# A change to a kernel

A Trainium2 kernel in Tile for eight cores. Each change is traced through the code before it is run; then its result is given, and at the end why.

## The inputs

From the reference program:

~~~python
D_MODEL = 2048
BATCH = 1
SEQ = 512
DEPTH = 2
N_MIXERS = 2
NORM_EPS = 1e-6
ATT_HEADS = 16
ATT_HEAD_DIM = 128
ATT_WIDTH = ATT_HEADS * ATT_HEAD_DIM
IDX_HEADS = 16
IDX_HEAD_DIM = 64
TOPK_MAX = 256
Q_BLOCK = 128
A_IN = 4 * ATT_WIDTH + IDX_HEADS * IDX_HEAD_DIM + IDX_HEAD_DIM + IDX_HEADS
REL_BUCKETS = 32
REL_MAX_DIST = 128
SSM_EXPAND = 2
SSM_INNER = SSM_EXPAND * D_MODEL
SSM_HEAD_DIM = 64
SSM_HEADS = SSM_INNER // SSM_HEAD_DIM
SSM_GROUPS = 8
SSM_STATE = 128
SSM_CONV = 4
SSM_CHUNK = 128
SSM_CONV_CH = SSM_INNER + 2 * SSM_GROUPS * SSM_STATE
B_IN = SSM_INNER + SSM_CONV_CH + SSM_HEADS
N_A_LAYERS = (DEPTH + N_MIXERS - 1) // N_MIXERS
N_B_LAYERS = DEPTH // N_MIXERS
kernel_name = "hybrid_dsa_ssd_interleaved"
_drawn_inputs = setup_float32
def setup_float32(seed: int = 0) -> dict:
    key = jax.random.key(0)
    ks = jax.random.split(key, 16)
    f32 = jnp.float32
    x = jax.random.normal(ks[0], (BATCH, SEQ, D_MODEL), f32)
    norm_w = 1.0 + 0.02 * jax.random.normal(ks[1], (DEPTH, D_MODEL), f32)
    a_w_in = jax.random.normal(ks[2], (N_A_LAYERS, D_MODEL, A_IN), f32) * D_MODEL ** -0.5
    a_w_out = jax.random.normal(ks[3], (N_A_LAYERS, ATT_WIDTH, D_MODEL), f32) * ATT_WIDTH ** -0.5
    rel_bias = 0.5 * jax.random.normal(ks[4], (REL_BUCKETS, ATT_HEADS), f32)
    b_w_in = jax.random.normal(ks[5], (N_B_LAYERS, D_MODEL, B_IN), f32) * D_MODEL ** -0.5
    b_conv_w = jax.random.normal(ks[6], (N_B_LAYERS, SSM_CONV, SSM_CONV_CH), f32) * SSM_CONV ** -0.5
    b_conv_b = 0.01 * jax.random.normal(ks[7], (N_B_LAYERS, SSM_CONV_CH), f32)
    dt0 = jnp.exp(jax.random.uniform(ks[8], (N_B_LAYERS, SSM_HEADS), f32,
                                     math.log(1e-3), math.log(1e-1)))
    b_dt_bias = dt0 + jnp.log(-jnp.expm1(-dt0))
    b_a_log = jnp.log(jax.random.uniform(ks[9], (N_B_LAYERS, SSM_HEADS), f32, 1.0, 16.0))
    b_d = 1.0 + 0.1 * jax.random.normal(ks[10], (N_B_LAYERS, SSM_HEADS), f32)
    b_norm_w = 1.0 + 0.02 * jax.random.normal(ks[11], (N_B_LAYERS, SSM_INNER), f32)
    b_w_out = jax.random.normal(ks[12], (N_B_LAYERS, SSM_INNER, D_MODEL), f32) * SSM_INNER ** -0.5
    final_norm_w = 1.0 + 0.02 * jax.random.normal(ks[13], (D_MODEL,), f32)
    return {"x": x, "norm_w": norm_w, "a_w_in": a_w_in, "a_w_out": a_w_out, "rel_bias": rel_bias,
            "b_w_in": b_w_in, "b_conv_w": b_conv_w, "b_conv_b": b_conv_b, "b_dt_bias": b_dt_bias,
            "b_a_log": b_a_log, "b_d": b_d, "b_norm_w": b_norm_w, "b_w_out": b_w_out,
            "final_norm_w": final_norm_w}
def setup_float32(seed=0):
    import zlib
    import numpy as np
    out = dict(_drawn_inputs(seed))
    spreads = {}
    factors = {'b_conv_b': 5.589, 'b_norm_w': 4.043, 'final_norm_w': 2.774}
    for name, (base, spread) in spreads.items():
        noise = np.random.default_rng([zlib.crc32(name.encode()), seed]).standard_normal(out[name].shape)
        drawn = base * np.exp(spread * noise) if base else spread * noise
        out[name] = __import__('jax').numpy.asarray(drawn.astype(out[name].dtype))
    for name, factor in factors.items():
        out[name] = (out[name] * factor).astype(out[name].dtype)
    return out
def setup_inputs():
    return {k: jnp.asarray(v).astype(jnp.bfloat16) for k, v in setup_float32(0).items()}
~~~

## The kernel

This version passes the check below. Parts that the changes do not touch are left out, as marked.

~~~python
import math
import numpy as np
import ml_dtypes
from concourse import mybir
import concourse.bass as bass
BF = mybir.dt.bfloat16
F32 = mybir.dt.float32
AF = mybir.ActivationFunctionType
ALU = mybir.AluOpType
AX = mybir.AxisListType
NEG = -1e30
EPS = 1e-6
D = 2048
# ... lines 14 to 25 left out
class _InOrder:
    def __init__(self, tc, engine):
        self._tc, self._engine, self._last = tc, engine, None
    def __getattr__(self, name):
        fn = getattr(self._engine, name)
        return lambda *args, **kw: self.chain(fn(*args, **kw))
    def chain(self, ins):
        if self._last is not None:
            self._tc.add_manual_dep(
                ins.ins, self._last,
                mybir.DependencyInfo(mybir.DependencyClass.NoSync, mybir.DependencyReason.DATA),
                reason="program order")
        self._last = ins.ins.name
        return ins
def _tables():
    bf = ml_dtypes.bfloat16
    eye = np.eye(128, dtype=np.float32)
    triu = np.triu(np.ones((128, 128), np.float32))
    q = np.arange(128)[:, None] % 64
    delta = (q == np.arange(64)[None, :]).astype(np.float32)
# ... lines 46 to 49 left out
    onehot = np.zeros((33, 640), np.float32)
    onehot[np.where(n >= 0, bucket, 32), np.arange(640)] = 1.0
    cb = np.concatenate([eye, triu, delta], axis=1).astype(bf)
    row = np.arange(128)[:, None]
    half, i, p = row // 64, row % 64 // 16, row % 16
    u = np.arange(368)[None, :]
    causal = np.where(half * 256 + u <= 128 * i + p + 112, 0.0, NEG).astype(np.float32)
    return cb, onehot.astype(bf), eye, causal
def kernel(tc, ins, outs):
    nc = tc.nc
    G = [list(range(8))]
# ... lines 61 to 66 stand in the diff
    eye_d = nc.inline_tensor(eye_np, name="tab_eye")
    cau_d = nc.inline_tensor(causal_np, name="tab_causal")
    skew_d = nc.dram_tensor("skew_scratch", [2, 128 * 640], BF)
    x_d = ins["x"][0]
    awi = ins["a_w_in"][0]
    bwi = ins["b_w_in"][0]
    def after(ins_from, trig):
        tc.add_manual_dep(
            ins_from.ins, trig.ins.name,
            mybir.DependencyInfo(mybir.DependencyClass.Sync, mybir.DependencyReason.DATA),
            reason="load behind an exchange")
    from contextlib import ExitStack
    st = ExitStack()
    with st:
        P = st.enter_context(tc.sbuf_pool(name="keep", bufs=1))
        PS = st.enter_context(tc.psum_pool(name="psum", bufs=1))
        def acc(name):
            return PS.tile([128, 512], F32, name=name, tag="acc", bufs=4)
        def sm(name):
            return PS.tile([128, 512], F32, name=name, tag="sm", bufs=2)
        def tp(name):
            return PS.tile([128, 1024], BF, name=name, tag="tp", bufs=2)
        def keep(shape, dt, name, bufs=1, tag=None):
            return P.tile(shape, dt, name=name, tag=tag or name, bufs=bufs)
        pa_cm = tc.sbuf_pool(name="phase_a", bufs=1)
        A = pa_cm.__enter__()
        px_cm = tc.sbuf_pool(name="phase_x", bufs=1)
        X = px_cm.__enter__()
        def at(shape, dt, name, tag=None, bufs=1):
            return A.tile(shape, dt, name=name, tag=tag or name, bufs=bufs)
        def xt_(shape, dt, name, tag=None, bufs=1):
            return X.tile(shape, dt, name=name, tag=tag or name, bufs=bufs)
        iq_all = at([128, 8, 64], BF, "iq_all")
        ik_all = at([128, 8, 64], BF, "ik_all")
        mask_all = at([128, 4, 2, 256], BF, "mask_all")
        oA = [keep([128, 8, 258], BF, f"oA{i}") for i in range(4)]
# ... lines 103 to 136 stand in the diff
        vb = at([128, 16 + 256 + 4], BF, "vb")
        onesf = keep([128, 128], F32, "onesf")
        GP.memset(onesf[:], 1.0)
        oneb = keep([128, 128], BF, "oneb")
        nc.vector.memset(oneb[:], 1.0)
        mhalf = keep([128, 4], F32, "mhalf")
        GP.memset(mhalf[:], -0.5)
        def rsqrt_cols(ss, n, width, name):
            t = P.tile([128, 4], F32, name=name + "_m", tag="rs_m", bufs=4)
            GP.tensor_scalar(t[:, 0:n], ss, 1.0 / width, EPS, op0=ALU.mult, op1=ALU.add)
            r = P.tile([128, 4], F32, name=name, tag="rs_r", bufs=16)
            GP.tensor_tensor(out=r[:, 0:n], in0=t[:, 0:n], in1=mhalf[:, 0:n], op=ALU.pow)
            return r
# ... lines 150 to 157 stand in the diff
        for _ in range(10):
            PE.matmul(wps[:].rearrange("p (a b) -> p a b", a=4), lhsT=oneb[:], rhs=oneb[:].unsqueeze(1).to_broadcast([128, 4, 128]), start=True, stop=True)
        Th = at([128, 2, 512], BF, "Th")
        skews = []
        for h in range(2):
            vr = xt_([128, 640], BF, f"vr{h}")
            p1, p2 = acc("vr1"), sm("vr2")
            lw = relb[:, h:h + 1].to_broadcast([33, 128])
            PE.matmul(p1[:], lhsT=lw, rhs=onehot[:, 0:512], start=True, stop=True)
            PE.matmul(p2[:, 0:128], lhsT=lw, rhs=onehot[:, 512:640], start=True, stop=True)
            nc.scalar.activation(vr[:, 0:512], p1[:], AF.Copy)
            nc.scalar.activation(vr[:, 512:640], p2[:, 0:128], AF.Copy)
            skews.append(vr)
        nwp = tp("nwp")
        PE.transpose(nwp[:, 0:16], nw_r[:], idb[0:16, 0:16])
        nw0 = at([128, 16], F32, "nw0")
        nc.vector.tensor_copy(nw0[:], nwp[:, 0:16])
        xT = at([128, 16, 512], BF, "xT")
        ss0 = at([128, 4], F32, "ss0")
        for j in range(4):
            for hf in range(2):
                t = PS.tile([128, 1024], BF, name="xtp", tag="acc", bufs=4)
                for k8 in range(8):
                    k = hf * 8 + k8
                    PE.transpose(t[:, k8 * 128:(k8 + 1) * 128], x_n[j][:, k * 128:(k + 1) * 128], idb)
                js = slice(j * 128, (j + 1) * 128)
                nc.vector.tensor_tensor(
                    out=xT[:, hf * 8:hf * 8 + 5, js], in0=t[:, 0:640].rearrange("p (k t) -> p k t", k=5),
# ... lines 186 to 194 left out
        def send(dst, src, sem, wait=True, **kw):
            inc = cc.remote_dma_broadcast_einops(dst, src, remote_sem=cc.sems[sem], **kw)
            GP.chain(cc.last_trigger)
            if wait:
                cc.wait_inc(cc.sems[sem], inc, acquire=[dst])
            return cc.last_trigger
        st_cc = tc.collective(replica_groups=G, sems=11,
                              shared_outs=[iq_all[:], ik_all[:], mask_all[:]] + [t[:] for t in oA] + [t[:] for t in hA])
        cc = st_cc.__enter__()
        ps = acc("iq_ps")
        for k in range(16):
            PE.matmul(ps[:], lhsT=w_iq[:, k, :], rhs=xT[:, k, :], start=k == 0, stop=k == 15)
        xown = at([128, 16, 2, 4, 16], BF, "xown")
        for e in range(2):
            nc.vector.tensor_copy(xown[:, :, e], xT[:].rearrange("p k (i s t) -> p k i (s t)", i=4, s=8)[:, :, :, bass.ds(pid_v * 16, 16)])
        iqs = at([128, 8, 4, 16], BF, "iqs")
        nc.vector.tensor_copy(iqs[:].rearrange("q s i p -> q i s p"), ps[:].rearrange("q (i s p) -> q i s p", i=4, s=8))
        ps = sm("ik_ps")
        for k in range(16):
            PE.matmul(ps[:, 0:64], lhsT=w_ik[:, k].rearrange("p e c -> p (e c)"), rhs=xown[:, k, 0].rearrange("p i t -> p (i t)"), start=k == 0, stop=k == 15)
        iks = at([128, 64], BF, "iks")
        nc.vector.tensor_copy(iks[:], ps[:, 0:64])
        send(iq_all[:], iqs[:].rearrange("q s i p -> q s (i p)"), 0, rearrange="R q S f -> S q R f")
        trig_iq = send(ik_all[:], iks[:], 10, repeat="R p f -> S p R f")
        ps = sm("iw_ps")
        for k in range(16):
            PE.matmul(ps[:, 0:16], lhsT=xown[:, k].rearrange("p e i t -> p (e i t)"), rhs=w_iw[:, k, :], start=k == 0, stop=k == 15)
        iw = at([128, 8], F32, "iw")
        iwv = ps[:, 0:16].rearrange("q (r e) -> q r e", e=2)
        nc.vector.tensor_copy(iw[0:64, :], iwv[0:64, :, 0])
        nc.vector.tensor_copy(iw[64:128, :], iwv[64:128, :, 1])
        wd = at([128, 8, 64], BF, "wd")
        nc.vector.tensor_tensor(out=wd[:], in0=delta.unsqueeze(1).to_broadcast([128, 8, 64]),
# ... lines 228 to 267 stand in the diff
        def yt(shape, dt, name, tag=None, bufs=1):
            return Y.tile(shape, dt, name=name, tag=tag or name, bufs=bufs)
        rs0 = rsqrt_cols(ss0[:], 4, D, "rs0")
        def proj(w, c, name):
            ps = acc(name)
            for k in range(16):
                PE.matmul(ps[:], lhsT=w[:, k, c * 128:(c + 1) * 128], rhs=xT[:, k, :], start=k == 0, stop=k == 15)
            return ps
        qT = at([128, 2, 512], BF, "qT")
        kT = at([128, 2, 512], BF, "kT")
# ... lines 278 to 296 stand in the diff
        nc.vector.tensor_copy(ikT[:].rearrange("p (i r t) -> p r i t", i=4, r=8), ik_all[:].rearrange("p r (i t) -> p r i t", i=4))
        rel = [yt([128, 512], BF, f"rel{r}", tag="rel", bufs=4) for r in range(8)]
        sc_ps = sm("sc_ps")
        def combine(r):
            for hf in range(2):
                PE.matmul(sc_ps[hf * 64:hf * 64 + 64, 0:256], lhsT=wd[:, r, :], rhs=rel[r][:, hf * 256:hf * 256 + 256], start=r == 0, stop=r == 7)
        for r in range(8):
# ... lines 304 to 312 stand in the diff
        combine(7)
        score = yt([128, 256], F32, "score")
        nc.vector.tensor_tensor(out=score[:], in0=sc_ps[:, 0:256], in1=rrow2[:], op=ALU.mult)
        nc.vector.tensor_tensor(out=score[:], in0=score[:], in1=cau[:, bass.ds(112 - pid_v * 16, 256)], op=ALU.add)
        tcol = tp("tcol")
        for c in range(6):
            PE.transpose(tcol[:, c * 8:(c + 1) * 8], rw[:, c * 128:(c + 1) * 128], idb[0:8, 0:8])
        cols = keep([128, 6, 8], F32, "cols")
        nc.scalar.activation(cols[:], tcol[:, 0:48].rearrange("p (c r) -> p c r", c=6), AF.Copy)
        vf = keep([128, 16 + 256 + 4], F32, "vf")
        nc.scalar.activation(vf[:], vb[:], AF.Copy)
        dtb, fnw, dcol = vf[:, 0:8], vf[:, 16:272], vf[:, 272:276]
        arow = keep([128, 8], F32, "arow")
        nc.scalar.activation(arow[:], vf[:, 8:16], AF.Exp)
        nc.scalar.activation(arow[:], arow[:], AF.Copy, scale=-1.0)
        La = yt([64, 128], F32, "La")
# ... lines 329 to 334 stand in the diff
                src_ = score if r == 0 else work
                nc.vector.max(m8[:], src_[:])
                if r < 15:
# ... lines 338 to 343 stand in the diff
        scaled(qT[:, 0, :], proj(w_q, 0, "q_ps"), 128 ** -0.5)
        rounds(9, 14)
        scaled(qT[:, 1, :], proj(w_q, 1, "q_ps"), 128 ** -0.5)
        rounds(14, 16)
        cand = yt([64, 132], F32, "cand")
        Lav, Lbv = La[:].rearrange("p (r e) -> p e r", e=8), Lb[:].rearrange("p (r e) -> p e r", e=8)
        for e in range(8):
# ... lines 351 to 353 left out
        thr = yt([128, 1], F32, "thr")
        nc.vector.tensor_reduce(out=thr[0:64, :], in_=cand[:, 0:129], axis=AX.X, op=ALU.max)
        nc.vector.tensor_copy(thr[64:128, :], thr[0:64, :])
        msk = yt([128, 256], BF, "msk")
        nc.vector.tensor_scalar(msk[:], score[:], thr[:], NEG, op0=ALU.is_lt, op1=ALU.mult)
        inc = 0
        for hf in range(2):
            inc += cc.remote_dma_broadcast_einops(mask_all[:, :, hf, :], msk[hf * 64:hf * 64 + 64, :], remote_sem=cc.sems[1],
                                                  repeat="R (i p) f -> S (R p) i f", sizes={"i": 4, "p": 16})
# ... lines 363 to 379 stand in the diff
                PE.matmul(ps[:, 0:256], lhsT=xT[:, k, j * 128:(j + 1) * 128], rhs=w_v[:, k, :], start=k == 0, stop=k == 15)
            nc.scalar.activation(v_n[:, j, :], ps[:, 0:256], AF.Copy, scale=rs0[:, j:j + 1])
        def gproj(j):
            ps = acc("g_ps")
            js = slice(j * 128, (j + 1) * 128)
            for c in range(2):
                for k in range(16):
                    PE.matmul(ps[:, c * 128:(c + 1) * 128], lhsT=w_g[:, k, c * 128:(c + 1) * 128], rhs=xT[:, k, js], start=k == 0, stop=k == 15)
            gh = yt([128, 2, 128], F32, "gh", bufs=2)
            th = yt([128, 2, 128], F32, "gth", bufs=2)
            nc.vector.scalar_tensor_tensor(gh[:], ps[:, 0:256].rearrange("p (c t) -> p c t", c=2), 0.5,
                                           rrow[:, js].unsqueeze(1).to_broadcast([128, 2, 128]), op0=ALU.mult, op1=ALU.mult)
            nc.scalar.activation(th[:], gh[:], AF.Tanh)
            nc.vector.scalar_tensor_tensor(sg[:, :, js], th[:], 1.0, gh[:], op0=ALU.add, op1=ALU.mult)
        pns = {}
        def logits(i):
            W = (i + 1) * 128
            ts = slice(i * 128, (i + 1) * 128)
            for h in range(2):
                lg = acc("lg")
                PE.matmul(lg[:, 0:W], lhsT=qT[:, h, ts], rhs=kT[:, h, 0:W], start=True, stop=False)
                PE.matmul(lg[:, 0:W], lhsT=idb, rhs=Th[:, h, 512 - W:512], start=False, stop=i == 0)
                if i:
                    PE.matmul(lg[:, 0:W], lhsT=idb, rhs=mask_all[:, i].rearrange("p h f -> p (h f)")[:, 0:W], start=False, stop=True)
                mx = keep([128, 1], F32, f"mx{i}{h}", tag="mx", bufs=4)
                nc.vector.tensor_reduce(out=mx[:], in_=lg[:, 0:W], axis=AX.X, op=ALU.max, negate=True)
                pr = keep([128, 512], BF, f"pr{i}{h}", tag="pr", bufs=2)
                sm_ = keep([128, 1], F32, f"sme{i}{h}", tag="sme", bufs=4)
# ... lines 408 to 434 left out
        def wout(i):
            ps = acc("wo_ps")
# ... lines 437 to 445 left out
            sq = P.tile([128, 256], BF, name=f"wsq{i}", tag="wsq", bufs=2)
# ... lines 447 to 450 left out
        def wout_fin(i):
            hp, sq, xb = wos[i]
# ... lines 453 to 457 left out
            xt = tp("xbt")
            for j in range(2):
                PE.transpose(xt[:, j * 128:(j + 1) * 128], xb[:, j * 128:(j + 1) * 128], idb)
            nc.scalar.activation(xnat[i][:], xt[:, 0:256], AF.Copy)
# ... lines 462 to 466 left out
        wBz = wB("wBz", pid * 512, 512, trig_o)
# ... lines 468 to 473 left out
        trig_h = cc.last_trigger
# ... lines 475 to 479 left out
        gproj(3)
        logits(3)
        py_cm.__exit__(None, None, None)
        pa_cm.__exit__(None, None, None)
        Bp = st.enter_context(tc.sbuf_pool(name="phase_b", bufs=1, reuse_waits="tile"))
        def bt(shape, dt, name, bufs=2, tag=None):
# ... lines 486 to 492 stand in the diff
        sd = bt([128, 8, 64], F32, "sd", 1)
        T = [dict() for _ in range(4)]
        def gathered_rs(buf, f, width, name):
            s = bt([128, 4], F32, name + "_s", 1)
            nc.vector.tensor_reduce(out=s[:, 0:1], in_=buf[:, :, f:f + 2], axis=AX.XY, op=ALU.add)
            return rsqrt_cols(s[:, 0:1], 1, width, name)
        def group(i, specs, name, mid=None):
            ps = acc(name)
            for c, (w, c0) in enumerate(specs):
                if c == 2 and mid is not None:
                    mid()
                for k in range(16):
# ... lines 505 to 511 stand in the diff
            if i == 0:
                GP.memset(xc[:, :, 0:3], 0.0)
            else:
                GP.tensor_copy(xc[:, :, 0:3], T[i - 1]["xc"][:, :, 128:131])
            pd = sm("dt_ps")
            for k in range(16):
                PE.matmul(pd[:, 0:8], lhsT=hA[i][:, k // 2, (k % 2) * 128:(k % 2 + 1) * 128], rhs=wBd[:, k, :], start=k == 0, stop=k == 15)
            rp = sm("rb_ps")
            row_of(rp[:, 0:128], rs[:, 0:1], f"dg1_{i}")
            rb = t["rb"] = bt([128, 128], F32, "rb")
            nc.scalar.activation(rb[:], rp[:, 0:128], AF.Copy)
            d0 = bt([128, 8], F32, "d0")
            nc.vector.scalar_tensor_tensor(d0[:], pd[:, 0:8], rs[:, 0:1], dtb, op0=ALU.mult, op1=ALU.add)
            dt = t["dt"] = bt([128, 8], F32, "dt")
            nc.scalar.activation(dt[:], d0[:], AF.Softplus)
            dA = bt([128, 8], F32, "dA")
            nc.vector.tensor_tensor(out=dA[:], in0=dt[:], in1=arow[:], op=ALU.mult)
            hi = t["hi"] = bt([128, 8], BF, "hi")
# ... lines 530 to 535 stand in the diff
        def projxx(i):
            xc, rb = T[i]["xc"], T[i]["rb"]
            pg = group(i, [(wBx, c * 128) for c in range(4)], "x_ps")
            nc.vector.tensor_tensor(out=xc[:, 0:4, 3:131], in0=pg[:].rearrange("p (c t) -> p c t", c=4),
                                    in1=rb[:].unsqueeze(1).to_broadcast([128, 4, 128]), op=ALU.mult)
        def projz(i, mid=None):
            t = T[i]
            pg = group(i, [(wBz, c * 128) for c in range(4)], "z_ps", mid)
            zz = bt([128, 4, 128], F32, "zz", 1)
            nc.vector.scalar_tensor_tensor(zz[:], pg[:].rearrange("p (c t) -> p c t", c=4), 0.5,
                                           t["rb"][:].unsqueeze(1).to_broadcast([128, 4, 128]), op0=ALU.mult, op1=ALU.mult)
            thz = bt([128, 4, 128], F32, "thz", tag="thc")
            nc.scalar.activation(thz[:], zz[:], AF.Tanh)
            sz = t["sz"] = bt([128, 4, 128], BF, "sz")
            nc.vector.scalar_tensor_tensor(sz[:], thz[:], 1.0, zz[:], op0=ALU.add, op1=ALU.mult)
        def conv(i):
            t = T[i]
            xc, hi, lo = t["xc"], t["hi"], t["lo"]
            pc = sm("acs_ps")
            PE.matmul(pc[:, 0:8], lhsT=triu, rhs=hi[:], start=True, stop=False)
# ... lines 556 to 562 stand in the diff
                for q, c in enumerate(cs):
                    o_ = ps[:, q * 128:(q + 1) * 128]
                    PE.matmul(o_, lhsT=dcv[:, c, 4, :], rhs=oneb[:], start=True, stop=False)
                    for k in range(4):
                        PE.matmul(o_, lhsT=dcv[:, c, k, :], rhs=xc[:, c, k:k + 128], start=False, stop=k == 3)
                thc = bt([128, 4, 128], F32, "thc")
                pv_ = ps[:, 0:n * 128].rearrange("p (c t) -> p c t", c=n)
                nc.scalar.activation(thc[:, 0:n, :], pv_, AF.Tanh)
                nc.vector.scalar_tensor_tensor(xs[:, cs[0]:cs[-1] + 1, :], thc[:, 0:n, :], 1.0, pv_, op0=ALU.add, op1=ALU.mult)
            E = t["E"] = bt([128, 8, 128], BF, "E", 1)
            Eo = t["Eo"] = bt([128, 8, 128], BF, "Eo", 1)
            cd = t["cd"] = bt([128, 8], F32, "cd")
            for q in range(2):
                R = acc("R_ps")
                for hh in range(4):
                    h = q * 4 + hh
                    o_ = R[:, hh * 128:(hh + 1) * 128]
                    PE.matmul(o_, lhsT=hi[:, h:h + 1].to_broadcast([128, 128]), rhs=triu, start=True, stop=False)
                    PE.matmul(o_, lhsT=lo[:, h:h + 1].to_broadcast([128, 128]), rhs=triu, start=False, stop=True)
                Rv = R[:].rearrange("p (h t) -> p h t", h=4)
# ... lines 583 to 585 left out
                arg = bt([128, 4, 128], F32, "arg", tag="thc")
                nc.vector.tensor_tensor(out=arg[:], in0=Rv, in1=mneg[:].unsqueeze(1).to_broadcast([128, 4, 128]), op=ALU.add)
                for hh in range(4):
                    h = q * 4 + hh
                    nc.scalar.activation(E[:, h, :], arg[:, hh, :], AF.Exp, bias=nacs[:, h:h + 1])
        def turn(i):
            t = T[i]
            xs = t["xs"]
# ... lines 594 to 600 stand in the diff
            PE.matmul(pcb[:, 0:128], lhsT=xs[:, 4, :], rhs=xs[:, 5, :], start=True, stop=True)
            cbm = t["cbm"] = bt([128, 128], BF, "cbm")
            nc.scalar.activation(cbm[:], pcb[:, 0:128], AF.Copy)
        def ssd(i):
            t = T[i]
            xs, E, Eo, xtp, xt, cbm = t["xs"], t["E"], t["Eo"], t["xtp"], t["xt"], t["cbm"]
            Gm = bt([128, 8, 128], BF, "Gm", 1)
            nc.vector.tensor_tensor(out=Gm[:], in0=E[:], in1=cbm[:].unsqueeze(1).to_broadcast([128, 8, 128]), op=ALU.mult)
            if i:
                Ch = bt([128, 8, 128], BF, "Ch", 1)
                nc.vector.tensor_tensor(out=Ch[:], in0=Eo[:], in1=xs[:, 5, :].unsqueeze(1).to_broadcast([128, 8, 128]), op=ALU.mult)
                stb = T[i - 1]["stb"]
            y = acc("y_ps")
            for c in range(4):
                PE.matmul(y[:, c * 128:(c + 1) * 128], lhsT=dsk[:, c, :], rhs=xs[:, c, :], start=c == 0, stop=False)
            for h in range(8):
                o_ = y[(h % 2) * 64:(h % 2 + 1) * 64, (h // 2) * 128:(h // 2 + 1) * 128]
                PE.matmul(o_, lhsT=xt[:, h, :], rhs=Gm[:, h, :], start=False, stop=i == 0 and h > 5)
# ... lines 619 to 630 stand in the diff
                xd = bt([128, 8, 64], BF, "xd", 1)
                GP.tensor_tensor(out=xd[:], in0=xt[:], in1=E[:, :, 127].unsqueeze(2).to_broadcast([128, 8, 64]), op=ALU.mult)
                S = sm("S_ps")
                PE.matmul(S[:], lhsT=Bn[:], rhs=xd[:].rearrange("p h c -> p (h c)"), start=True, stop=True)
                Sv = S[:].rearrange("p (h c) -> p h c", h=8)
                if i == 0:
                    nc.vector.tensor_copy(state[:], Sv)
                else:
                    GP.tensor_tensor(out=sd[:], in0=state[:], in1=t["cd"][:].unsqueeze(2).to_broadcast([128, 8, 64]), op=ALU.mult)
                    nc.vector.tensor_tensor(out=state[:], in0=Sv, in1=sd[:], op=ALU.add)
                stb = t["stb"] = bt([128, 8, 64], BF, "stb")
                nc.scalar.activation(stb[:], state[:], AF.Copy)
        def ssd_fin(i):
            sq, up = T[i]["sq"], T[i]["up"]
            s1 = sm("uss_ps")
# ... lines 646 to 658 stand in the diff
            x2 = bt([128, 256], F32, "x2", 1)
            nc.vector.scalar_tensor_tensor(x2[:], ps[:, 0:256], rs[:, 0:1], xnat[i][:], op0=ALU.mult, op1=ALU.add)
            fp = bt([128, 258], BF, "fp")
            ssf = bt([128, 1], F32, "ssf")
            sqo = bt([128, 256], BF, "sqo", 1)
            nc.scalar.activation(sqo[:], x2[:], AF.Square, accum_out=ssf[:])
            nc.vector.tensor_tensor(out=fp[:, 0:256], in0=x2[:], in1=fnw, op=ALU.mult)
            put_sum(fp, 256, ssf[:])
# ... lines 667 to 681 stand in the diff
        projxx(0)
        pvt(3)
        projz(0, lambda: pv(3))
        wout(2)
# ... lines 686 to 696 stand in the diff
        for i in range(1, 4):
# ... lines 698 to 703 stand in the diff
                projx(i + 1)
                projxx(i + 1)
                ssd(i)
            else:
                out_mm(2, 0, 20)
                turn(3)
                ssd(3)
# ... lines 711 to 720 left out
        st_cc.__exit__(None, None, None)
~~~

## The check

Each version is built for the chip and then run in the instruction-level simulator with its race detector on. The run must end, and the outputs must be finite and agree with the reference within bounds. A version can fail by a data race, a semaphore race, a deadlock, NaN or inf, wrong values, a read of memory that it has not written, or a refusal by the build. The simulator fills memory that was never written with NaN and refuses most reads of bytes that still belong to an earlier tile. Tile gives a tile its slot at its first write; tiles of one tag take their slots in the order in which the code first writes them, while other ready work may be reordered; a deadlock over slots is found when the kernel is built.

## Change 1, to the kernel above

~~~diff
--- before.py
+++ after.py
@@ -61,6 +61,7 @@
     PE = _InOrder(tc, nc.tensor)
     AC = _InOrder(tc, nc.scalar)
     GP = _InOrder(tc, nc.gpsimd)
+    SP = _InOrder(tc, nc.sync)
     cb_np, oh_np, eye_np, causal_np = _tables()
     cb_d = nc.inline_tensor(cb_np, name="tab_cb")
     oh_d = nc.inline_tensor(oh_np, name="tab_oh")
@@ -103,34 +104,35 @@
         hA = [keep([128, 8, 258], BF, f"hA{i}") for i in range(4)]
         x_n = [xt_([128, 2048], BF, f"x_n{j}") for j in range(4)]
         cb = keep([128, 320], BF, "cb")
-        nc.sync.dma_start(out=cb[:], in_=cb_d[:, :])
+        SP.dma_start(out=cb[:], in_=cb_d[:, :])
+        idb, triu, delta = cb[:, 0:128], cb[:, 128:256], cb[:, 256:320]
+        SP.dma_start(out=x_n[0][:], in_=x_d[0:128, :])
         relb = xt_([33, 2], BF, "relb")
         nc.vector.memset(relb[:], NEG)
-        nc.sync.dma_start(out=relb[0:32, :], in_=ins["rel_bias"][:, :])
+        SP.dma_start(out=relb[0:32, :], in_=ins["rel_bias"][:, :])
         onehot = xt_([33, 640], BF, "onehot")
-        nc.sync.dma_start(out=onehot[:], in_=oh_d[:, :])
+        SP.dma_start(out=onehot[:], in_=oh_d[:, :])
         nw_r = xt_([16, 128], BF, "nw_r")
-        nc.sync.dma_start(out=nw_r[:], in_=ins["norm_w"][0].rearrange("(k p) -> k p", p=128))
-        for j in range(4):
-            nc.sync.dma_start(out=x_n[j][:], in_=x_d[j * 128:(j + 1) * 128, :])
-        idb, triu, delta = cb[:, 0:128], cb[:, 128:256], cb[:, 256:320]
+        SP.dma_start(out=nw_r[:], in_=ins["norm_w"][0].rearrange("(k p) -> k p", p=128))
+        for j in range(1, 4):
+            SP.dma_start(out=x_n[j][:], in_=x_d[j * 128:(j + 1) * 128, :])
         pid = nc.sync.partition_id()
         pid_v = nc.vector.partition_id()
         w_iq = xt_([128, 16, 128], BF, "w_iq")
-        nc.sync.dma_start(out=w_iq[:], in_=awi[:, bass.ds(pid * 128 + 8192, 128)].rearrange("(k p) c -> p k c", p=128))
+        SP.dma_start(out=w_iq[:], in_=awi[:, bass.ds(pid * 128 + 8192, 128)].rearrange("(k p) c -> p k c", p=128))
         w_ik = at([128, 16, 2, 64], BF, "w_ik")
-        nc.sync.dma_start(out=w_ik[:, :, 0, :], in_=awi[:, 9216:9280].rearrange("(k p) c -> p k c", p=128))
+        SP.dma_start(out=w_ik[:, :, 0, :], in_=awi[:, 9216:9280].rearrange("(k p) c -> p k c", p=128))
         w_iw = at([128, 16, 16], BF, "w_iw")
-        nc.sync.dma_start(out=w_iw[:], in_=awi[:, 9280:9296].rearrange("(k p) c -> p k c", p=128))
-        idf = keep([128, 128], F32, "idf")
-        nc.sync.dma_start(out=idf[:], in_=eye_d[:, :])
-        cau = at([128, 368], F32, "cau")
-        nc.sync.dma_start(out=cau[:], in_=cau_d[:, :])
+        SP.dma_start(out=w_iw[:], in_=awi[:, 9280:9296].rearrange("(k p) c -> p k c", p=128))
         def wA(name, sec):
             t = at([128, 16, 256], BF, name, tag="wA", bufs=3)
-            d = nc.sync.dma_start(out=t[:], in_=awi[:, bass.ds(pid * 256 + sec * 2048, 256)].rearrange("(k p) c -> p k c", p=128))
+            d = SP.dma_start(out=t[:], in_=awi[:, bass.ds(pid * 256 + sec * 2048, 256)].rearrange("(k p) c -> p k c", p=128))
             return t, d
         w_k, _ = wA("w_k", 1)
+        idf = keep([128, 128], F32, "idf")
+        SP.dma_start(out=idf[:], in_=eye_d[:, :])
+        cau = at([128, 368], F32, "cau")
+        SP.dma_start(out=cau[:], in_=cau_d[:, :])
         rw = at([8, 768], BF, "rw")
         GP.memset(rw[:], 0.0)
         cw_d, cbias_d = ins["b_conv_w"][0], ins["b_conv_b"]
@@ -150,8 +152,8 @@
         def put_sum(dst, f, src):
             nc.vector.tensor_copy(dst[:, f:f + 1], src)
             nc.vector.tensor_tensor(out=dst[:, f + 1:f + 2], in0=src, in1=dst[:, f:f + 1], op=ALU.subtract)
-        def row_of(ps_slice, col, name, eng=None):
-            dg = P.tile([128, 128], F32, name=name, tag="diag", bufs=2)
+        def row_of(ps_slice, col, name, pool=None):
+            dg = (pool or P).tile([128, 128], F32, name=name, tag="diag", bufs=4 if pool else 2)
             nc.vector.tensor_scalar(dg[:], idf[:], col, None, op0=ALU.mult)
             PE.matmul(ps_slice, lhsT=onesf[:], rhs=dg[:], start=True, stop=True)
         wps = acc("warm_ps")
@@ -228,40 +230,42 @@
                                 in1=iw[:].unsqueeze(2).to_broadcast([128, 8, 64]), op=ALU.mult)
         iqd = at([128, 8, 2, 64], BF, "iqd")
         GP.memset(iqd[:], 0.0)
-        for lo, off, n in ((0, pid * 512, 512), (512, pid * 128 + 4096, 128), (640, pid * 128 + 5120, 128)):
-            nc.sync.dma_start(out=rw[0:4, lo:lo + n], in_=cw_d[:, bass.ds(off, n)])
-            nc.sync.dma_start(out=rw[4:5, lo:lo + n], in_=cbias_d[:, bass.ds(off, n)])
-        nc.sync.dma_start(out=rw[5:6, 0:512], in_=ins["b_norm_w"][:, :])
-        nc.sync.dma_start(out=rw[6:7, 0:256], in_=ins["norm_w"][1:2, bass.ds(pid * 256, 256)])
-        for h in range(2):
-            nc.sync.dma_start(out=skew_d[h].rearrange("(p r) -> p r", r=640), in_=skews[h][:])
         w_q, d = wA("w_q", 0)
         after(d, trig_iq)
+        for lo, off, n in ((0, pid * 512, 512), (512, pid * 128 + 4096, 128), (640, pid * 128 + 5120, 128)):
+            SP.dma_start(out=rw[0:4, lo:lo + n], in_=cw_d[:, bass.ds(off, n)])
+            SP.dma_start(out=rw[4:5, lo:lo + n], in_=cbias_d[:, bass.ds(off, n)])
+        SP.dma_start(out=rw[5:6, 0:512], in_=ins["b_norm_w"][:, :])
+        SP.dma_start(out=rw[6:7, 0:256], in_=ins["norm_w"][1:2, bass.ds(pid * 256, 256)])
         w_v, _ = wA("w_v", 2)
         for h in range(2):
-            nc.sync.dma_start(out=Th[:, h, :], in_=skew_d[h, 127:127 + 639 * 128].rearrange("(p r) -> p r", r=639)[:, 0:512])
+            SP.dma_start(out=skew_d[h].rearrange("(p r) -> p r", r=640), in_=skews[h][:])
         with nc.allow_non_contiguous_dma(reason="small vectors"):
-            nc.sync.dma_start(out=vb[:, 0:8], in_=ins["b_dt_bias"][0:1, :].to_broadcast([128, 8]))
-            nc.sync.dma_start(out=vb[:, 8:16], in_=ins["b_a_log"][0:1, :].to_broadcast([128, 8]))
-            nc.sync.dma_start(out=vb[:, 16:272], in_=ins["final_norm_w"][:].unsqueeze(0).to_broadcast([128, 256]))
+            SP.dma_start(out=vb[:, 0:8], in_=ins["b_dt_bias"][0:1, :].to_broadcast([128, 8]))
+            SP.dma_start(out=vb[:, 8:16], in_=ins["b_a_log"][0:1, :].to_broadcast([128, 8]))
+            SP.dma_start(out=vb[:, 16:272], in_=ins["final_norm_w"][:].unsqueeze(0).to_broadcast([128, 256]))
             for e in range(2):
-                nc.sync.dma_start(out=vb[e * 64:(e + 1) * 64, 272:276],
+                SP.dma_start(out=vb[e * 64:(e + 1) * 64, 272:276],
                                   in_=ins["b_d"][0:1, :].rearrange("o (q e) -> o q e", e=2)[:, :, e].to_broadcast([64, 4]))
+        for h in range(2):
+            SP.dma_start(out=Th[:, h, :], in_=skew_d[h, 127:127 + 639 * 128].rearrange("(p r) -> p r", r=639)[:, 0:512])
         xo = keep([128, 4, 256], BF, "xo")
-        nc.sync.dma_start(out=xo[:], in_=x_d[:, bass.ds(pid * 256, 256)].rearrange("(j p) c -> p j c", p=128))
+        SP.dma_start(out=xo[:], in_=x_d[:, bass.ds(pid * 256, 256)].rearrange("(j p) c -> p j c", p=128))
         def wB(name, off, n, trig=None):
             t = keep([128, 16, n], BF, name)
             half = 8 if n >= 256 else 16
             for k0 in range(0, 16, half):
-                d = nc.sync.dma_start(out=t[:, k0:k0 + half, :], in_=bwi[k0 * 128:(k0 + half) * 128, bass.ds(off, n)].rearrange("(k p) c -> p k c", p=128))
+                d = SP.dma_start(out=t[:, k0:k0 + half, :], in_=bwi[k0 * 128:(k0 + half) * 128, bass.ds(off, n)].rearrange("(k p) c -> p k c", p=128))
                 if trig is not None:
                     after(d, trig)
             return t
         wo = keep([128, 16, 256], BF, "wo")
-        nc.sync.dma_start(out=wo[:], in_=ins["a_w_out"][0].rearrange("(k p) c -> p k c", p=128))
+        SP.dma_start(out=wo[:], in_=ins["a_w_out"][0].rearrange("(k p) c -> p k c", p=128))
+        w_g, _ = wA("w_g", 3)
         wBx = wB("wBx", pid * 512 + 4096, 512)
-        w_g, _ = wA("w_g", 3)
         wBB = wB("wBB", pid * 128 + 8192, 128)
+        wBC = wB("wBC", pid * 128 + 9216, 128)
+        wBd = wB("wBd", pid * 8 + 10240, 8)
         px_cm.__exit__(None, None, None)
         py_cm = tc.sbuf_pool(name="phase_y", bufs=1, reuse_waits="tile")
         Y = py_cm.__enter__()
@@ -278,19 +282,20 @@
         sg = keep([128, 2, 512], BF, "sg")
         v_n = keep([128, 4, 256], BF, "v_n")
         def scaled(dst, ps, scale):
-            tmp = yt([128, 512], F32, "ptmp", bufs=2)
-            nc.scalar.activation(tmp[:], ps[:], AF.Copy, scale=scale)
-            GP.tensor_tensor(out=dst, in0=tmp[:], in1=rrow[:], op=ALU.mult)
-        ps_k0 = proj(w_k, 0, "k_ps")
+            nc.vector.scalar_tensor_tensor(dst, ps[:], scale, rrow[:], op0=ALU.mult, op1=ALU.mult)
+        ps_k0 = acc("k_ps")
+        def k0_step(k):
+            PE.matmul(ps_k0[:], lhsT=w_k[:, k, 0:128], rhs=xT[:, k, :], start=k == 0, stop=k == 15)
+        for k in range(8):
+            k0_step(k)
         rrp = sm("rrp")
         for j in range(4):
-            row_of(rrp[:, j * 128:(j + 1) * 128], rs0[:, j:j + 1], f"dg0_{j}")
+            row_of(rrp[:, j * 128:(j + 1) * 128], rs0[:, j:j + 1], f"dg0_{j}", Y)
         rrow = yt([128, 512], F32, "rrow")
-        nc.scalar.activation(rrow[:], rrp[:], AF.Copy)
+        AC.activation(rrow[:], rrp[:], AF.Copy)
         rrow2 = yt([128, 256], F32, "rrow2")
-        nc.vector.tensor_copy(rrow2[0:64, :], rrp[0:64, 0:256])
-        nc.vector.tensor_copy(rrow2[64:128, :], rrp[64:128, 256:512])
-        scaled(kT[:, 0, :], ps_k0, 1.0)
+        for hf in range(2):
+            AC.activation(rrow2[hf * 64:hf * 64 + 64, :], rrp[hf * 64:hf * 64 + 64, hf * 256:hf * 256 + 256], AF.Copy)
         for e in range(2):
             nc.vector.tensor_copy(iqd[e * 64:(e + 1) * 64, :, e, :], iq_all[e * 64:(e + 1) * 64, :, :])
         ikT = at([128, 512], BF, "ikT")
@@ -304,9 +309,10 @@
             ps = acc("dots")
             PE.matmul(ps[:], lhsT=iqd[:, r].rearrange("p e t -> p (e t)"), rhs=ikT[:], start=True, stop=True)
             if r % 2 == 0:
-                nc.scalar.activation(rel[r][:], ps[:], AF.Relu)
+                AC.activation(rel[r][:], ps[:], AF.Relu)
             else:
                 nc.vector.tensor_scalar(rel[r][:], ps[:], 0.0, None, op0=ALU.max)
+            k0_step(8 + r)
             if r >= 2:
                 combine(r - 2)
         combine(6)
@@ -329,6 +335,15 @@
         Lb = yt([64, 136], F32, "Lb")
         GP.memset(Lb[:, 128:136], 3e38)
         work = yt([128, 256], F32, "work")
+        dcv = keep([128, 6, 5, 128], BF, "dcv")
+        dsk = keep([128, 4, 128], BF, "dsk")
+        mneg = keep([128, 128], BF, "mneg")
+        jobs = [lambda: GP.tensor_scalar(mneg[:], triu, 1.0, -NEG, op0=ALU.subtract, op1=ALU.mult)]
+        for c in (4, 5, 0, 1, 2, 3):
+            for k in range(5):
+                jobs.append(lambda c=c, k=k: GP.tensor_scalar(dcv[:, c, k, :], idb, cols[:, c, k:k + 1], 0.5, op0=ALU.mult, op1=ALU.mult))
+        for c in range(4):
+            jobs.append(lambda c=c: GP.tensor_scalar(dsk[:, c, :], idb, dcol[:, c:c + 1], 1.0, op0=ALU.mult, op1=ALU.mult))
         def rounds(r0, r1):
             for r in range(r0, r1):
                 m8 = yt([128, 8], F32, f"m8_{r}", tag="m8", bufs=16)
@@ -338,6 +353,9 @@
                     nc.vector.match_replace(out=work[:], in_to_replace=m8[:], in_values=src_[:], imm_value=-3e38)
                 GP.tensor_copy(La[:, r * 8:r * 8 + 8], m8[0:64, :])
                 GP.tensor_copy(Lb[:, (15 - r) * 8:(16 - r) * 8], m8[64:128, :])
+                for job in jobs[2 * r:2 * r + 2]:
+                    if r < 15:
+                        job()
         rounds(0, 4)
         scaled(kT[:, 1, :], proj(w_k, 1, "k_ps"), 1.0)
         rounds(4, 9)
@@ -363,17 +381,8 @@
             GP.chain(cc.last_trigger)
         trig_m = cc.last_trigger
         cc.wait_inc(cc.sems[1], inc, acquire=[mask_all[:]])
-        dcv = keep([128, 6, 5, 128], BF, "dcv")
-        dsk = keep([128, 4, 128], BF, "dsk")
-        for c in (4, 5, 0, 1, 2, 3):
-            for k in range(5):
-                GP.tensor_scalar(dcv[:, c, k, :], idb, cols[:, c, k:k + 1], 0.5, op0=ALU.mult, op1=ALU.mult)
-        for c in range(4):
-            GP.tensor_scalar(dsk[:, c, :], idb, dcol[:, c:c + 1], 1.0, op0=ALU.mult, op1=ALU.mult)
-        mneg = keep([128, 128], BF, "mneg")
-        GP.tensor_scalar(mneg[:], triu, 1.0, -NEG, op0=ALU.subtract, op1=ALU.mult)
-        wBC = wB("wBC", pid * 128 + 9216, 128, trig_m)
-        wBd = wB("wBd", pid * 8 + 10240, 8, trig_m)
+        for job in jobs[30:]:
+            job()
         def vproj(j):
             ps = acc("v_ps")
             for k in range(16):
@@ -486,7 +495,7 @@
             return Bp.tile(shape, dt, name=name, tag=tag or name, bufs=bufs)
         wob = bt([128, 32, 256], BF, "wob", 1)
         for k0 in range(0, 32, 8):
-            after(nc.sync.dma_start(out=wob[:, k0:k0 + 8, :], in_=ins["b_w_out"][0, k0 * 128:(k0 + 8) * 128, :].rearrange("(k p) c -> p k c", p=128)), trig_h)
+            after(SP.dma_start(out=wob[:, k0:k0 + 8, :], in_=ins["b_w_out"][0, k0 * 128:(k0 + 8) * 128, :].rearrange("(k p) c -> p k c", p=128)), trig_h)
         uA = [bt([128, 8, 514], BF, f"uA{i}", 1) for i in range(4)]
         fA = oA
         state = bt([128, 8, 64], F32, "state", 1)
@@ -505,7 +514,7 @@
                     PE.matmul(ps[:, c * 128:(c + 1) * 128], lhsT=w[:, k, c0:c0 + 128],
                                      rhs=hA[i][:, k // 2, (k % 2) * 128:(k % 2 + 1) * 128], start=k == 0, stop=k == 15)
             return ps
-        def projx(i):
+        def prep(i):
             t = T[i]
             rs = gathered_rs(hA[i], 256, D, f"rs1_{i}")
             xc = t["xc"] = bt([128, 6, 131], BF, "xc")
@@ -530,6 +539,8 @@
             nc.vector.tensor_copy(hi[:], dA[:])
             lo = t["lo"] = bt([128, 8], BF, "lo")
             nc.vector.tensor_tensor(out=lo[:], in0=dA[:], in1=hi[:], op=ALU.subtract)
+        def projx(i):
+            xc, rb = T[i]["xc"], T[i]["rb"]
             pg = group(i, [(wBB, 0), (wBC, 0)], "bc_ps")
             nc.vector.tensor_tensor(out=xc[:, 4:6, 3:131], in0=pg[:, 0:256].rearrange("p (c t) -> p c t", c=2),
                                     in1=rb[:].unsqueeze(1).to_broadcast([128, 2, 128]), op=ALU.mult)
@@ -556,7 +567,7 @@
             PE.matmul(pc[:, 0:8], lhsT=triu, rhs=lo[:], start=False, stop=True)
             nacs = bt([128, 8], F32, "nacs")
             nc.vector.tensor_scalar(nacs[:], pc[:, 0:8], -1.0, None, op0=ALU.mult)
-            xs = t["xs"] = bt([128, 6, 128], BF, "xs")
+            xs = t["xs"] = bt([128, 6, 128], BF, "xs", 1)
             for cs in ((4, 5), (0, 1, 2, 3)):
                 ps = acc("cv_ps")
                 n = len(cs)
@@ -594,7 +605,7 @@
             xtp = t["xtp"] = tp("xs_t")
             for c in range(5):
                 PE.transpose(xtp[:, c * 128:(c + 1) * 128], xs[:, c, :], idb)
-            xt = t["xt"] = bt([128, 8, 64], BF, "xt")
+            xt = t["xt"] = bt([128, 8, 64], BF, "xt", 1)
             nc.vector.tensor_tensor(out=xt[:], in0=xtp[:, 0:512].rearrange("p (h c) -> p h c", h=8),
                                     in1=t["dt"][:].unsqueeze(2).to_broadcast([128, 8, 64]), op=ALU.mult)
             pcb = sm("cb_ps")
@@ -619,12 +630,16 @@
                 if i:
                     PE.matmul(o_, lhsT=stb[:, h, :], rhs=Ch[:, h, :], start=False, stop=h > 5)
             u0 = bt([128, 4, 128], BF, "u0", 1)
-            nc.vector.tensor_tensor(out=u0[:], in0=y[:].rearrange("p (c t) -> p c t", c=4), in1=t["sz"][:], op=ALU.mult)
             sq = t["sq"] = bt([128, 4, 128], BF, "usq", 1)
-            nc.scalar.activation(sq[:], u0[:], AF.Square)
-            up = t["up"] = bt([128, 514], BF, "up")
-            for c in range(4):
-                nc.vector.tensor_scalar(up[:, c * 128:(c + 1) * 128], u0[:, c, :], cols[:, c, 5:6], None, op0=ALU.mult)
+            up = t["up"] = bt([128, 514], BF, "up", 1)
+            yv = y[:].rearrange("p (c t) -> p c t", c=4)
+            for c0, c1 in ((0, 4),) if i < 3 else ((0, 2), (2, 4)):
+                nc.vector.tensor_tensor(out=u0[:, c0:c1], in0=yv[:, c0:c1], in1=t["sz"][:, c0:c1], op=ALU.mult)
+                nc.scalar.activation(sq[:, c0:c1], u0[:, c0:c1], AF.Square)
+                for c in range(c0, c1):
+                    nc.vector.tensor_scalar(up[:, c * 128:(c + 1) * 128], u0[:, c, :], cols[:, c, 5:6], None, op0=ALU.mult)
+                if c1 == 2:
+                    send(uA[i][:, :, 0:256], up[:, 0:256], i, repeat="R p f -> S p R f")
             if i < 3:
                 Bn = bt([128, 128], BF, "Bn")
                 nc.scalar.activation(Bn[:], xtp[:, 512:640], AF.Copy)
@@ -646,13 +661,17 @@
             for c in range(4):
                 PE.matmul(s1[:, 0:1], lhsT=sq[:, c, :], rhs=oneb[:, 0:1], start=c == 0, stop=c == 3)
             put_sum(up, 512, s1[:, 0:1])
-            send(uA[i][:], up[:], i, repeat="R p f -> S p R f")
+            if i < 3:
+                send(uA[i][:], up[:], i, repeat="R p f -> S p R f")
+            else:
+                send(uA[i][:, :, 256:514], up[:, 256:514], 8, repeat="R p f -> S p R f")
         def out_mm(i, k0, k1):
             if k0 == 0:
                 T[i]["ob"] = acc("ob_ps")
             ps = T[i]["ob"]
-            for kt in range(k0, k1):
-                PE.matmul(ps[:, 0:256], lhsT=uA[i][:, kt // 4, (kt % 4) * 128:(kt % 4 + 1) * 128], rhs=wob[:, kt, :], start=kt == 0, stop=kt == 31)
+            for n in range(k0, k1):
+                r, c = n % 16 // 2, n // 16 * 2 + n % 2
+                PE.matmul(ps[:, 0:256], lhsT=uA[i][:, r, c * 128:(c + 1) * 128], rhs=wob[:, r * 4 + c, :], start=n == 0, stop=n == 31)
         def out_b(i):
             rs = gathered_rs(uA[i], 512, 4096, f"rs2_{i}")
             ps = T[i]["ob"]
@@ -667,15 +686,20 @@
             send(fA[i][:], fp[:], 4 + i, repeat="R p f -> S p R f")
         def final(i):
             rs = gathered_rs(fA[i], 256, D, f"rs3_{i}")
-            o = bt([128, 8, 256], BF, "o", 1)
-            a, b = (3, 6) if i == 3 else (0, 8)
-            if a:
-                nc.vector.tensor_scalar(o[:, 0:a, :], fA[i][:, 0:a, 0:256], rs[:, 0:1], None, op0=ALU.mult)
-                GP.tensor_scalar(o[:, b:8, :], fA[i][:, b:8, 0:256], rs[:, 0:1], 1.0, op0=ALU.mult, op1=ALU.mult)
-            nc.scalar.activation(o[:, a:b, :], fA[i][:, a:b, 0:256], AF.Copy, scale=rs[:, 0:1])
-            nc.sync.dma_start(out=outs[0][0, i * 128:(i + 1) * 128, :], in_=o[:].rearrange("p r c -> p (r c)"))
+            o = bt([128, 8, 256], BF, "o")
+            rows = outs[0][0, i * 128:(i + 1) * 128, :].rearrange("t (r c) -> t r c", r=8)
+            if i < 3:
+                nc.scalar.activation(o[:], fA[i][:, :, 0:256], AF.Copy, scale=rs[:, 0:1])
+                SP.dma_start(out=rows, in_=o[:])
+            else:
+                nc.vector.tensor_scalar(o[:, 0:4], fA[i][:, 0:4, 0:256], rs[:, 0:1], None, op0=ALU.mult)
+                SP.dma_start(out=rows[:, 0:4], in_=o[:, 0:4])
+                nc.scalar.activation(o[:, 4:6], fA[i][:, 4:6, 0:256], AF.Copy, scale=rs[:, 0:1])
+                GP.tensor_scalar(o[:, 6:8], fA[i][:, 6:8, 0:256], rs[:, 0:1], 1.0, op0=ALU.mult, op1=ALU.mult)
+                nc.scalar.dma_start(out=rows[:, 4:8], in_=o[:, 4:8])
         wout(1)
         pvt(2)
+        prep(0)
         projx(0)
         wout_fin(1)
         pv(2)
@@ -686,11 +710,12 @@
         conv(0)
         wout_fin(2)
         wout(3)
+        prep(1)
         turn(0)
         projx(1)
         wout_fin(3)
         st_cc.__exit__(None, None, None)
-        st_cc = tc.collective(replica_groups=G, sems=8, shared_outs=[t[:] for t in uA] + [t[:] for t in fA])
+        st_cc = tc.collective(replica_groups=G, sems=9, shared_outs=[t[:] for t in uA] + [t[:] for t in fA])
         cc = st_cc.__enter__()
         projxx(1)
         ssd(0)
@@ -698,6 +723,7 @@
             projz(i, lambda: ssd_fin(i - 1))
             conv(i)
             if i < 3:
+                prep(i + 1)
                 out_mm(i - 1, 0, 32)
                 turn(i)
                 out_b(i - 1)
~~~

### Trace

1. The hunks in order:
- An `SP` in-order wrapper on the sync queue is added. Loads move onto it: `x_n[0]` comes second, and `idf` and `cau` come after `w_k`.
- `row_of` takes a pool, tag `diag`, 4 slots when given.
- `w_q` moves ahead of the `rw` loads, the skew stores move after `w_v`, the `Th` loads after `vb`, and `w_g` ahead of `wBx`. `wBC` and `wBd` move up and lose `trig_m`.
- `scaled` becomes one vector instruction. `k_ps` is split into `k0_step`. `rrow` and `rrow2` move to `AC`. The line `scaled(kT[:, 0, :], ps_k0, 1.0)` is deleted.
- The dots loop gains `k0_step(8 + r)`.
- `dcv`, `dsk` and `mneg` become `jobs`, issued in `rounds` with a tail after the mask exchange.
- `wob` loads go onto `SP`. `projx` is split into `prep` and `projx`. `xs`, `xt` and `up` drop to one slot.
- The i = 3 send of `up` is split over semaphores 3 and 8, with `sems=9`. `out_mm` is reordered, `final` is split, and `prep` calls are inserted.

2. SP ordering. Could the chained queue block on itself through tag `wA`, bufs=3? First writes run `w_k`, `w_q`, `w_v`, `w_g`, so `w_g` needs the slot of `w_k`. The last reader of `w_k` is `proj(w_k, 1, "k_ps")`, after `rounds(0, 4)`. What precedes it needs `iq_all`, `ik_all`, `cau`, `rw` and `vb`, whose loads precede `w_g` on SP. Neither `wBx` nor `wBC`, queued behind `w_g`, feeds it. No cycle results.

3. Skew round trip. The two stores to `skew_d[h]` precede the two `Th` loads that read `skew_d[h, 127:...]`. The Trainium skill says that two DMAs on one queue are not ordered and that the completion semaphore must be waited for. The DRAM tensor is one traced tensor with a write and then a read, and Tile tracks read-after-write dependencies through its access history. The program order store, then load, survives the move.

4. `row_of(..., Y)`: four tiles `dg0_0` to `dg0_3`, 4 slots of 512 bytes per partition, in a pool entered earlier at `Y = py_cm.__enter__()`. Each is written by vector from `idf` and read by PE; `idf` is loaded on SP after `w_k`, before the queue's later items. Closed.

5. `scaled` as a vector instruction: `dst` bf16 in SBUF, `in0` = `ps[:]` from PSUM, `in1` = `rrow` in SBUF. The skill allows at most one PSUM tensor input for a vector instruction, and there is one. `rrow` is written by `AC.activation(rrow[:], rrp[:], AF.Copy)` earlier in the code. Both `rrow2` halves keep their partitions, 0 to 63 from columns 0:256 and 64 to 127 from 256:512, as the removed copies had them. Legal.

6. The split first key projection. The trips `for k in range(8)` issue k = 0 to 7, with start only at k = 0. The dots loop issues `k0_step(8)` at r = 0, `k0_step(12)` at r = 4 and `k0_step(15)` at r = 7, where stop is set. `ps_k0` holds one of four `acc` banks throughout, and `dots` rotates over the other three or waits for an eviction by `AC` or vector. The accumulating group is alone in its bank, so no `first_mm` of `dots` clears it. The sum in `ps_k0` comes out complete.

7. Who then reads `ps_k0`? The passing code had `scaled(kT[:, 0, :], ps_k0, 1.0)` right after `rrow2`; the diff removes it with a minus. Is it put back later? Following the new code: the `iqd` copies, `ikT`, `rel`, the dots loop, `combine(6)`, `combine(7)`, `score`, `tcol`, `cols`, `vf`, `arow`, `La`, `Lb`, `work`, the jobs, `rounds(0, 4)`, and then `scaled(kT[:, 1, :], proj(w_k, 1, "k_ps"), 1.0)`. That writes index 1 only. Next come `scaled(qT[:, 0, :], ...)` and `scaled(qT[:, 1, :], ...)`. No printed line writes `kT[:, 0, :]`.

8. Could an omitted line do it? Before-file line 303 is `for r in range(8):`, lines 304 to 312 are in the hunk, 313 to 328 are printed, and 329 to 343 are covered by hunks and printed lines. Lines 351 to 353 lie between the head of the `cand` loop and `thr`, and 408 to 434 follow the softmax tiles; both are unchanged, and the old file wrote the slice with the line now deleted. The printed lines therefore leave `kT[:, 0, :]` without a writer.

9. Is it read? `logits(i)` runs `for h in range(2)` and issues `PE.matmul(lg[:, 0:W], lhsT=qT[:, h, ts], rhs=kT[:, h, 0:W], start=True, stop=False)`. At h = 0 this reads `kT[:, 0, 0:W]`, with W = 128 at i = 0 and W = 512 at i = 3; the printed `logits(3)` call is enough. `kT = at([128, 2, 512], BF, "kT")` has its own tag in `phase_a`, so its 2 KiB per partition is its own, and only bytes 1024 to 2047 are filled. The first 1024 bytes carry the simulator's NaN fill. The first effect is a read of unwritten memory; NaN logits, row maxima and outputs would follow from it.

10. `jobs`: 1 + 30 + 4 = 35 entries. Trip r = 0 takes 0 and 1, r = 7 takes 14 and 15, r = 14 takes 28 and 29, r = 15 takes none, and `jobs[30:]` takes the last five. `cols`, `dcol`, `triu` and `idb` are written earlier in the code. All 35 run once.

11. `prep`. `prep(1)` copies `T[0]["xc"][:, :, 128:131]` after `projx(0)` and `projxx(0)`. `prep(2)` follows `projxx(1)` in code. The readers of one-slot `xs`, `xt` and `up` of turn i − 1 are issued before the writers of turn i: `ssd(0)` before `conv(1)`, and `ssd_fin(0)` inside `projz(1)`. Holds.

12. Split send for i = 3: columns 0:256 on semaphore 3, 256:514 on 8, while `fA` uses 4 to 7; nine semaphores cover 0 to 8. `out_mm` with n = 0 to 15 gives c in {0, 1}, all in the first half, and n = 16 to 31 gives c in {2, 3}. For r = 7, c = 3 the weight index is 31. Each kt occurs once.

13. `final`: for i = 3, columns 0:4 on vector, 4:6 on scalar, 6:8 on GP, all SBUF operands; the two stores cover 0:4 and 4:8. Complete.

14. Weighing: the SP reorder, the jobs, the split send and the slot cuts close on printed lines. The one fault is the deleted eviction of `ps_k0`, met on every schedule at the first h = 0 logits matmul, well before the second collective. The forecast is a read of never-written `kT[:, 0, :]`; NaN downstream is its secondary form.

Verdict before the run: it reads memory that it has not written, or goes out of bounds (chance of passing: 4 in 100).

### Result

The version read memory that it had not written, or went out of bounds.

~~~text
concourse.bass_interp.WorkerFailure: Worker process crashed during simulation: 1 (exit code 1), 2 (exit code 1), 3 (exit code 1), 4 (exit code 1), 5 (exit code 1), 6 (exit code 1), 7 (exit code 1), 8 (exit code 1)
Worker 1 raised RuntimeError: Attempt to read data for sbuf tensor kT_417 (id: 60) accessed memory that's uninitialized
(The other workers' errors are in this exception's `raised`, and on stderr.)
~~~

## Trying a fix

Steps 7 to 9 found it: `kT_417`, reported uninitialized by worker 1, is `kT`, whose index 0 `logits` reads at h = 0. Deleting `scaled(kT[:, 0, :], ps_k0, 1.0)` left it unwritten. The repair must evict `ps_k0` after `k0_step(15)`, hence after the dots loop.

~~~diff
--- before.py
+++ after.py
@@ -318,4 +318,5 @@
         combine(6)
         combine(7)
+        scaled(kT[:, 0, :], ps_k0, 1.0)
         score = yt([128, 256], F32, "score")
         nc.vector.tensor_tensor(out=score[:], in0=sc_ps[:, 0:256], in1=rrow2[:], op=ALU.mult)
~~~

The restored line reads `ps_k0` after all 16 trips and writes the missing half of `kT` before any logits. It adds no tile. `ps_k0` keeps its `acc` bank slightly longer, but `rrow` is already written and the eviction waits for nothing later, so no slot cycle arises. The remaining risk is a fault in the second collective or the split send, which the early crash may have hidden; their counts and ranges close on the printed lines. Chance of passing: 88 in 100.

The patched version passed the check.

The patched version passed, which confirms that the missing eviction was the whole fault under this check; it was not run on a chip. The patch cures it and gives up no printed part of the change: `k0_step` stays interleaved with the dots and `scaled` stays one vector instruction. Directly before `rounds(0, 4)` would be another place. The pass does not prove the other hunks singly.

## Why change 1 failed

The rule comes from the check: an ordinary matmul's read of SBUF bytes that no instruction wrote is refused. Before the change `proj` issued all 16 steps at once, and the eviction right after `rrow2` stood behind both the finished sum and its scale. The split moved the end of the sum into the dots loop, so the eviction had to move behind it, not disappear.

By the code a chip would be harmed: the h = 0 head on each core would multiply whatever bytes lay in that slice of SBUF. Not run.

The trace in hindsight. The forecast was right, and by the right cause. Steps 7 to 9 decided it, and they hold. Step 2 is loose where it counts `iq_all` and `ik_all` among the loads on SP: `send` fills them by broadcasts chained on `GP`, ahead of `w_q` in the code, so its conclusion stands.

Step 8 rested partly on left-out lines, which the change leaves alone. Step 3 rested on Tile's tracking of a DRAM tensor. The patched version keeps the SP order, the jobs, the split send on semaphores 3 and 8 and the one-slot tiles, so its pass settles these doubts for the check, not for a chip. No second fault showed.

To carry over. When a change splits a projection into interleaved steps, check that the accumulated PSUM tile still has a reader, and that each slice of the destination that a later loop reads still has a writer.
